# A change to a kernel

A Trainium2 kernel in raw Bass. Each change is traced through the code before it is run; then its result is given, and at the end why.

## The inputs

From the reference program:

~~~python
D_MODEL = 2048
BATCH = 1
SEQ = 256
DEPTH = 1
SSM_WIDTH = D_MODEL // 2
SSM_GROUP = 16
SSM_GROUPS = SSM_WIDTH // SSM_GROUP
SSM_STATE = 64
DT_MIN = 0.001
DT_MAX = 0.1
ATTN_HEADS = 8
HEAD_DIM = 128
ATTN_WIDTH = ATTN_HEADS * HEAD_DIM
MOBA_BLOCK = 256
MOBA_TOPK = 3
Q_BLOCK = 128
REL_BUCKETS = 32
REL_MAX_DIST = 128
D_FF = 4 * D_MODEL
N_MOD = 6
EPS = 1e-6
NEG_INF = -1e30
IN_WIDTH = SSM_WIDTH + 3 * ATTN_WIDTH + 2 * D_MODEL
NSA_WIDTH = D_MODEL // 2
NSA_HEADS = NSA_WIDTH // HEAD_DIM
NSA_KV_HEADS = max(1, NSA_HEADS // 4)
NSA_GROUP = NSA_HEADS // NSA_KV_HEADS
CMP_LEN = 32
CMP_STRIDE = 16
SLC_LEN = 64
N_SELECT = 16
FORCED_SCORE = 1e4
WINDOW = 512
WIN_BLOCK = 128
SLC_Q_CHUNK = 32
RNN_WIDTH = D_MODEL - NSA_WIDTH
RNN_BLOCKS = RNN_WIDTH // HEAD_DIM
RNN_BLOCK_DIM = RNN_WIDTH // RNN_BLOCKS
CONV_WIDTH = 4
LRU_C = 8.0
PEER_HEADS = 8
PEER_KEYS = 128
PEER_EXPERTS = PEER_KEYS * PEER_KEYS
PEER_TOPK = 16
PEER_DQ = 256
PEER_TOK_CHUNK = 128
ROPE_THETA = 10000.0
def setup_inputs(seed=0):
    out = dict(first_inputs(seed))
    for name, value in second_inputs(seed + 1).items():
        if name != "x":
            out[name + "_2"] = value
    return out
def setup_inputs(seed=0):
    import zlib
    import numpy as np
    out = dict(_drawn_inputs(seed))
    spreads = {}
    factors = {'rel_bias': 3.039,
     'norm_mix_g': 8.0,
     'ssm_a_re': 64.0,
     'ssm_a_im': 64.0,
     'ssm_log_dt': 64.0,
     'ssm_b_re': 64.0,
     'ssm_b_im': 64.0,
     'ssm_c_re': 64.0,
     'ssm_c_im': 64.0,
     'b_glu': 8.0,
     'norm_mlp_g': 5.101,
     'norm_mix_g_2': 6.627,
     'norm_ffn_g_2': 28.847,
     'q_norm_g_2': 8.0,
     'k_norm_g_2': 8.0,
     'cmp_pe_k_2': 185.983,
     'cmp_pe_v_2': 90.723,
     'gate_b_2': 6.156,
     'conv_b_2': 5.11,
     'lru_ba_2': 8.0,
     'lru_bi_2': 5.716,
     'out_g_attn_2': 58.659,
     'out_g_rnn_2': 67.644}
    for name, (base, spread) in spreads.items():
        noise = np.random.default_rng([zlib.crc32(name.encode()), seed]).standard_normal(out[name].shape)
        drawn = base * np.exp(spread * noise) if base else spread * noise
        out[name] = jnp.asarray(drawn.astype(out[name].dtype))
    for name, factor in factors.items():
        out[name] = (out[name] * factor).astype(out[name].dtype)
    return out
~~~

## The kernel

This version passes the check below. Parts that the changes do not touch are left out, as marked.

~~~python
from contextlib import ExitStack
import numpy as np
import concourse.bass as bass
from concourse import mybir
F32 = mybir.dt.float32
F32R = mybir.dt.float32r
I32 = mybir.dt.int32
U32 = mybir.dt.uint32
ALU = mybir.AluOpType
ACT = mybir.ActivationFunctionType
AX = mybir.AxisListType
P = 128
T = 256
D = 2048
DC = D // P
EPS = 1e-6
# ... lines 17 to 32 left out
PW = 1024
RAW, HI, AHEAD = 6, 4, 3
PAN = {}
# ... lines 36 to 42 left out
        PAN[name] = at
# ... lines 44 to 48 left out
def _heads():
    at = PAN["qkv"]
    for h in range(8):
# ... lines 52 to 56 left out
        if h == 0:
            first = at
# ... lines 59 to 66 left out
    for first, n in ((0, 16), (34, 8), (32, 1), (66, 2), (33, 1), (68, 16), (58, 8), (42, 16), (16, 16)):
# ... lines 68 to 70 left out
def _choice():
    wq, keys = PAN["wq"], PAN["keys"]
    ORDER[wq + 10:] = [keys, *range(wq + 10, wq + 32), keys, keys + 1]
    PAN["first_keys"], PAN["wq_rest"], PAN["keys"] = wq + 10, wq + 11, wq + 33
_choice()
STREAM = len(ORDER)
for _start in (PAN["u"], PAN["out"], PAN["ff"], PAN["xr"], PAN["out2"], PAN["wq"]):
# ... lines 78 to 83 stand in the diff
    def __init__(self, engine, semaphore):
        self.engine, self.semaphore, self.n = engine, semaphore, 0
    def __call__(self, instruction, wait=True):
# ... lines 87 to 90 left out
    def wait(self):
        self.engine.wait_ge(self.semaphore, self.n)
GRP = {}
FREED = []
def _groups():
    at, count = 0, {"a": 0, "d": 0, "f": 0}
    for name, n, by in (
        ("u", 8, "a"), ("head0", 3, "a"), ("glu", 8, "a"), ("heads", 21, "a"), ("merge", 16, "d"), ("out", 16, "d"),
        ("ff1_0", 16, "f"), ("ff2_0", 16, "d"), ("ff1_1", 16, "f"), ("ff2_1", 16, "d"),
        ("ff1_2", 16, "f"), ("ff2_2", 16, "d"), ("ff1_3", 16, "f"), ("ff2_3", 16, "d"),
        ("in2", 37, "a"), ("out2", 16, "d"), ("wq", 16, "d"),
    ):
        GRP[name] = at
        at += n
        for _ in range(n):
            count[by] += 1
            FREED.append(({"a": "freed_a", "d": "freed_d", "f": "fsum"}[by], count[by]))
_groups()
# ... lines 109 to 115 stand in the diff
IN2_PLACES = (*range(20, 28), 8, 9, 14, 15, *range(8), None, 10, 11, 12, 13, 16, 17, 18, 19, 28, 29, 30, 31)
def in2_bank(n):
    return n % 4 if n < 21 else n % 2
def in2_panel(n):
    for name, first, count in (("xg", 29, 8), ("ksw", 21, 8), ("gl", 20, 1), ("q", 13, 7), ("q0", 12, 1), ("kv", 8, 4)):
# ... lines 121 to 123 left out
BEATS = 48
# ... lines 125 to 128 left out
PICKS = 128
# ... lines 130 to 153 left out
    before = [r for r in range(q) if PLACES[r] == PLACES[q]]
# ... lines 155 to 179 left out
def _consts():
    at = 0
    for name, n in CON_N:
        CON[name] = (at, n)
        at += n
# ... lines 185 to 195 stand in the diff
def constants():
    out = np.zeros((P, CONSTS), np.float32)
# ... lines 198 to 214 left out
    add, mul = np.zeros((P, 2, 16), np.float32), np.zeros((P, 2, 16), np.float32)
# ... lines 216 to 235 left out
def build(nc, a):
    ctx = ExitStack()
    with ctx:
        def sb(name, shape, dt=F32):
            return ctx.enter_context(nc.sbuf_tensor(name, shape, dt))
        x_res = sb("x_res", [P, DC, T])
        cols = sb("cols", [P, COLS])
        con = sb("con", [P, CONSTS])
        ones = sb("ones", [P, P])
        mod = sb("mod", [P, 12 * DC])
        gain = sb("gain", [P, DC])
        rstd = sb("rstd", [P, 2, T])
        csil = sb("csil", [P, 2, DC])
        sg = sb("sg", [P, 4, T])
        mix = sb("mix", [P, 2, T])
        stat = sb("stat", [P, 5, 32])
        sp4 = sb("sp4", [P, 8])
        gate_t = sb("gate_t", [P, 2, 24])
        kcn = sb("kcn", [P, 32])
        kcn2 = sb("kcn2", [P, 32])
        kcr = sb("kcr", [P, 2, 32])
        vcx = sb("vcx", [P, 32])
# ... lines 258 to 263 stand in the diff
        raws = sb("raws", [P, RAW, PW])
        raw = [raws[:, i, :] for i in range(RAW)]
        a_raws = sb("a_raws", [P, HALVES, PW])
# ... lines 267 to 273 left out
        opa_hi, opa_lo = opa_both[:, :, 0, :], opa_both[:, :, 1, :]
        acts = sb("acts", [P, 32, T])
        tmp = acts[:, 16:32, :]
# ... lines 277 to 302 left out
        bias = [sg[:, h, :] if h < 2 else acts[:, 22 + h, :] for h in range(8)]
# ... lines 304 to 313 left out
        acc16 = a_acc[:, :, :].rearrange("p h (c t) -> p (h c) t", t=T)
        raw16 = a_raws[:, :, :].rearrange("p h (c t) -> p (h c) t", t=T)
        u_buf, r_buf = raw16[:, 0:8, :], raw16[:, 8:16, :]
# ... lines 317 to 344 left out
        ps = ctx.enter_context(nc.psum_tensor("ps", [P, 8, 512], F32))
        S = {n: ctx.enter_context(nc.semaphore("s_" + n)) for n in SEMS.split()}
# ... lines 347 to 349 left out
        def col(name, j=0, n=1):
            at = COL[name][0] + j
            return cols[:, at:at + n]
# ... lines 353 to 362 left out
        def modcol(v, n=DC, j=0):
            return mod[:, v * DC + j:v * DC + j + n]
# ... lines 365 to 429 left out
        def _(pe):
            def mm(out, lhs, rhs, start, stop):
                return nc.tensor.matmul(out, lhs, rhs, start=start, stop=stop)
            def panel(p, out, rhs, c0, first, last, ready=None):
# ... lines 434 to 441 stand in the diff
                m.then_inc(S["panel"], 1)
            def wide_panel(p, bank, both, c0, first, last, ready=None):
# ... lines 444 to 451 stand in the diff
                    m = mm(ps[:, bank, :], hi[:, b, :], both[:, c0 + b, :, :].rearrange("p x t -> p (x t)"),
                           first and b == 0, final)
                    if not final:
                        m = mm(ps[:, bank, 0:T], lo[:, b, :], both[:, c0 + b, 0, :], False, False)
                m.then_inc(S["panel"], 1)
            opa, opb = (opa_hi, opa_lo), (opb_hi, opb_lo)
            def linear(p0, g0, rhs, groups=16, ready=None, beat=None, swapped=False, sums=None, between=None,
                       both=None):
                def half(j, x):
                    if both is not None:
                        wide_panel(halves(p0, j, swapped)[x], j % 4, both, 8 * x, x == 0, x == 1,
                                   ready if j == 0 else None)
                        return
                    panel(halves(p0, j, swapped)[x], ps[:, j % 4, 0:T], rhs, 8 * x, x == 0, x == 1,
                          ready if j == 0 else None)
                for j in range(groups):
                    if g0 + j >= 4:
                        wait_freed(pe, g0 + j - 4)
                    half(j, 0)
                    if not (swapped and j < 4):
                        half(j, 1)
                    elif j == 3:
                        for i in range(4):
                            half(i, 1)
                    if between:
# ... lines 477 to 483 stand in the diff
                            sums(k)
# ... lines 485 to 490 stand in the diff
                        return None
                    if k == POOLED:
                        pe.wait_ge(S["part"], n)
                        mm(ps[:, 6, 0:T], ones[:, :], sum_t[:, 0, :], True, False)
                    pe.wait_ge(S["sq"], base + k + 1)
                    return mm(ps[:, 6, 0:T], ones[:, :], tmp[:, k, :], False, k == DC - 1)
                return add
# ... lines 498 to 514 left out
            def ada_sums(g):
                pe.wait_ge(S["adaf"], g + 2)
                pe.wait_ge(S["adacol"], g)
                fold_quarters(0, HALVES, True, True).then_inc(S["adaps"], 1)
# ... lines 519 to 528 left out
            def turn_rows(n, at, qc):
# ... lines 530 to 532 left out
                for kc in range(qc + 1):
                    m = nc.tensor.transpose(ps[:, 6 + n % 2, kc * P:(kc + 1) * P],
# ... lines 535 to 541 stand in the diff
            def direct_steps(q0, q1):
                for q in ON_PE:
# ... lines 544 to 572 left out
                m.then_inc(S["bt"], 1)
            def turn_next(j):
# ... lines 575 to 581 stand in the diff
            def drive(j):
                if j:
# ... lines 584 to 710 left out
            for n in range(1, 16):
                wait_freed(pe, GRP["merge"] + n - 2)
# ... lines 713 to 716 left out
                if n == 3:
                    pe.wait_ge(S["adacol"], 2)
# ... lines 719 to 732 stand in the diff
                panel(in2_panel(n) + x, ps[:, in2_bank(n), 0:T], opa, 8 * x, x == 0, x == 1)
            def group(n):
                part(n, 0)
                part(n, 1)
            def recurrent(r):
                p = PAN[f"lru{r}"]
                pe.wait_ge(S["lo"], p + 1)
# ... lines 740 to 877 left out
            for i in range(12):
                part(31 + i // 2, i % 2)
                if i == 0:
                    pe.wait_ge(S["ptct"], 4)
# ... lines 882 to 902 stand in the diff
                    panel(query_panel(j) + x, ps[:, j % 4, 0:T], opa, 8 * x, x == 0, x == 1)
            def turn_tokens(c):
                for b in range(4):
                    if c:
                        pe.wait_ge(S["hfc"], b + 1)
# ... lines 908 to 911 left out
            def key_scores(p, hps, c, b0):
                for hp in hps:
                    b = hp % 8
                    out = ps[:, b0 + hp // 4, (hp % 4) * P:(hp % 4 + 1) * P]
                    hi, lo = opb_hi[:, hp, c * P:(c + 1) * P], opb_lo[:, hp, c * P:(c + 1) * P]
# ... lines 917 to 959 left out
        def _(act):
# ... lines 961 to 970 left out
            def take(p0, n, dst, swapped=False, between=None):
                for j in range(n):
                    done = halves(p0, j, swapped)[1] + 1
                    split_to(done + AHEAD)
                    act.wait_ge(S["panel"], done)
                    nc.scalar.activation(dst(j), ps[:, j % 4, 0:T], ACT.Copy).then_inc(S["freed_a"], 1)
                    if between:
                        between(j)
            def keep_up(p0, n, swapped=False, square=None):
                for j in range(n):
                    split_to(halves(p0, j, swapped)[1] + 1 + AHEAD)
# ... lines 982 to 987 stand in the diff
                    wait_freed(act, group + k)
                    nc.scalar.activation(tmp[:, k, :], x_res[:, k, :], ACT.Square).then_inc(S["sq"], 1)
                return put
            def square_twice(group):
                def put(k):
                    wait_freed(act, group + k)
                    nc.scalar.activation(tmp[:, k, :], x_res[:, k, :], ACT.Square).then_inc(S["sq"], 1)
                    nc.scalar.activation(acts[:, k, :], x_res[:, k, :], ACT.Square,
                                         scale=col("norm_final_g", k)).then_inc(S["sq"], 1)
# ... lines 997 to 1000 left out
            def first_root():
                act.wait_ge(S["xload"], 16)
                for j in range(4):
                    s = slice(4 * j, 4 * j + 4)
# ... lines 1005 to 1023 stand in the diff
                    nk = P * (u // 2 % 2 + 1)
                    act.wait_ge(S["tp"], UNITS + u + 1)
                    if u >= 2:
                        act.wait_ge(S["pv"], UNITS + u - 1)
                    nc.scalar.activation(pt_buf[:, u % 2, 0:nk], ps[:, 6 + u % 2, 0:nk], ACT.Copy).then_inc(
                        S["ptc"], 1)
                if n < N2:
                    nk = P * (n // 2 % 2 + 1)
                    act.wait_ge(S["sm"], UNITS + n + 1)
                    nc.scalar.activation(p_buf[:, n % 4, 0:nk], p_buf[:, n % 4, 0:nk], ACT.Exp,
                                         bias=stat[:, 0, n:n + 1], scale=-1.0,
                                         accum_out=stat[:, 2, n:n + 1]).then_inc(S["ex"], 1)
            act.wait_ge(S["small"], 32)
            for b, name in enumerate(("c", "c_2")):
                nc.scalar.activation(csil[:, b, :], col(name, 0, DC), ACT.Sigmoid).then_inc(S["sigc"], 1)
            act.wait_ge(S["ang"], 1)
            for k in range(2):
                nc.scalar.activation(par(SI if k == 0 else CO), par(X1 if k == 0 else X2), ACT.Sin).then_inc(
# ... lines 1042 to 1048 stand in the diff
                                     ACT.Copy)
                nc.scalar.activation(ab_t[:, :, j, :], ps[:, 4 + j % 4, 2 * P:4 * P].rearrange("p (r s) -> p r s", r=2),
                                     ACT.Copy).then_inc(S["btc"], 1)
# ... lines 1052 to 1072 left out
            def head_exp(h):
                for qc in range(2):
                    u, nk = 2 * h + qc, P * (qc + 1)
                    act.wait_ge(S["sm"], u + 1)
                    nc.scalar.activation(prob[u % 4][:, 0:nk], prob[u % 4][:, 0:nk], ACT.Exp,
                                         bias=stat[:, 0, u:u + 1], scale=-1.0,
# ... lines 1079 to 1115 left out
            for n in range(16):
                base = PAN["merge"] + 6 * n
                for g in range(2):
                    split_to(base + 2 * g + 2 + AHEAD)
                    act.wait_ge(S["panel"], base + 2 * g + 2)
                    if g == 0:
                        wait_freed(act, GRP["merge"] + n - 2)
# ... lines 1123 to 1125 left out
                    for j in range(3):
                        merged_high(j)
# ... lines 1128 to 1134 stand in the diff
                    done, n = halves(PAN["ff"] + 64 * q, j, q == 0)[1] + 1, 16 * q + j
                    split_to(done + AHEAD)
                    act.wait_ge(S["panel"], done)
                    if n >= 2:
                        act.wait_ge(S["hid"], n - 1)
                    nc.scalar.activation(mix[:, n % 2, :], ps[:, j % 4, T:2 * T], ACT.Copy).then_inc(S["fhalf"], 1)
# ... lines 1141 to 1143 left out
            def square_hidden(n):
                act.wait_ge(S["fsum"], n + 1)
                link(nc.scalar.activation(mix[:, n % 2, :], mix[:, n % 2, :], ACT.Relu))
                link(nc.scalar.activation(mix[:, n % 2, :], mix[:, n % 2, :], ACT.Square))
                nc.scalar.activation(opb_hi[:, n % 16, :], mix[:, n % 2, :], ACT.Copy).then_inc(S["ffc"], 1)
# ... lines 1149 to 1156 stand in the diff
            def take_group(n):
                p = in2_panel(n)
                split_to(p + 2 + AHEAD)
                act.wait_ge(S["panel"], p + 2)
# ... lines 1161 to 1163 left out
            def gate_sigmoids(r, name, buf):
                act.wait_ge(S["panel"], PAN[f"lru{r}"] + 1)
                for k in range(8):
                    A(buf[:, k, :], ps[:, 4 + k // 2, (k % 2) * T:(k % 2 + 1) * T], ACT.Sigmoid,
                      bias=col(name, k)).then_inc(S["lsig"], 1)
# ... lines 1169 to 1230 left out
            for b in range(2):
                act.wait_ge(S["vtt2"], b + 1)
                for v in range(2):
                    ins = A(v_tok2[:, :, 2 * b + v, :], ps[:, 2 + 2 * b, 2 * v * P:2 * (v + 1) * P].rearrange(
# ... lines 1235 to 1244 left out
            for i in range(12):
# ... lines 1246 to 1253 left out
                if i == 10:
                    wait_freed(act, GRP["in2"] + 32)
                    A(acts[:, 28:32, :], acts[:, 28:32, :], ACT.Gelu).then_inc(S["lgel"], 1)
# ... lines 1257 to 1285 stand in the diff
                split_to(done + AHEAD)
                act.wait_ge(S["panel"], done)
                A(opb_hi[:, j, :], ps[:, j % 4, 0:T], ACT.Copy).then_inc(S["hid"], 1)
            def take_tokens(c):
                for b in range(4):
                    act.wait_ge(S["hft"], 4 * c + b + 1)
# ... lines 1292 to 1319 left out
            for c in range(2):
# ... lines 1321 to 1323 left out
                for i, k in enumerate(BY_PE):
# ... lines 1325 to 1328 left out
                    A(mix[:, i % 2, 0:P], ident, ACT.Identity,
                      scale=dots_t[:, c * PICKS + k:c * PICKS + k + 1]).then_inc(S["diag"], 1)
        @block.gpsimd
        def _(pool):
            link = Chain(pool, S["chain_p"])
            def load_a(q):
                if q >= EARLY + HALVES:
# ... lines 1336 to 1341 stand in the diff
            fr = par(FR).unsqueeze(2).broadcast_to([P, 32, 32])
            fi = par(FI).unsqueeze(2).broadcast_to([P, 32, 32])
# ... lines 1344 to 1362 left out
            for f in range(2):
# ... lines 1364 to 1366 left out
                for k in range(4 - f):
# ... lines 1368 to 1370 left out
                    c0, s0, c1, s1 = co[:, :, 0:m], si[:, :, 0:m], co[:, :, m:2 * m], si[:, :, m:2 * m]
# ... lines 1372 to 1403 left out
            def add_square(base, k, both):
# ... lines 1405 to 1408 left out
                for x in range(step):
                    src = tmp if x == 0 else acts
                    ins = TT(sum_t[:, x, :], src[:, 0, :] if k == 1 else sum_t[:, x, :], src[:, k, :], ALU.add)
# ... lines 1412 to 1418 left out
            for beat, base, both in ((0, 4, False), (128, 20, True)):
                for k in range(POOLED):
                    first = 64 * (3 + (beat + k) // BEATS) + beat_ada((beat + k) % BEATS)[0]
                    for q in range(loaded, min(first + HALVES, 64 * ADA_GROUPS)):
                        load_a(q)
                    loaded = max(loaded, min(first + HALVES, 64 * ADA_GROUPS))
                    if k == 1:
                        pool.wait_ge(S["ss"], 1 if beat == 0 else 2)
# ... lines 1427 to 1433 stand in the diff
                c, up, k = n // (2 * PICKS), n // PICKS % 2, n % PICKS
                slot, table, pick = SLOT[n], a["up"] if up else a["down"], c * PICKS + k
                if n in FIRST_OF:
                    pool.wait_ge(S["eix"], 1 + FIRST_OF[n])
                if n == FIRST:
                    pool.wait_ge(S["panel"], STREAM)
# ... lines 1440 to 1445 left out
        def _(dve):
            link = Chain(dve, S["chain_v"])
            V = nc.vector
            TT, TS, STT = V.tensor_tensor, V.tensor_scalar, V.scalar_tensor_tensor
# ... lines 1450 to 1483 left out
            def on_beat(b):
                g, at = 3 + b // BEATS, b % BEATS
                if b == 0:
                    ada_fold(0, HALVES, 64 * g - len(ON_PE))
                if b == 6 or b and at == 0:
                    ada_cols(g - 1)
                first, last = beat_ada(at)
                ada_steps(64 * g + first, 64 * g + last)
                if at == BEATS - 3:
                    ada_fold(0, HALVES, 64 * (g + 1) - len(ON_PE))
# ... lines 1494 to 1498 left out
            def norm_rows(beside):
# ... lines 1500 to 1503 left out
                for j in range(8):
                    beside(j)
                    s = slice(2 * j, 2 * j + 2)
                    TT(tmp[:, s, :], x_res[:, s, :], rstd[:, 1, :].unsqueeze(1).broadcast_to([P, 2, T]),
                       ALU.mult).then_inc(S["nt"], 1)
            def norm_gain(g_name, scale):
# ... lines 1510 to 1539 stand in the diff
                    dve.wait_ge(S["nh"], 8 + j + 1)
                    TT(opa_lo[:, s, :], tmp[:, s, :], opa_hi[:, s, :].bitcast(F32), ALU.subtract).then_inc(S["op"], 1)
            V.memset(mix[32:33, 1, 0:8], NEG).then_inc(S["init"], 1)
            V.memset(stat[:, :, :], 0.0).then_inc(S["init"], 1)
            for b, name in enumerate(("c", "c_2")):
                dve.wait_ge(S["sigc"], b + 1)
# ... lines 1546 to 1607 left out
            rest_to(2)
            ada_cols(0)
# ... lines 1610 to 1616 stand in the diff
                ar, ai_ = (par(i).unsqueeze(2).broadcast_to([P, 32, 32]) for i in (AR, AI))
                if part == 0:
# ... lines 1619 to 1782 left out
            for n in range(16):
# ... lines 1784 to 1798 left out
                for g in range(2):
                    dve.wait_ge(S["panel"], base + 5 + g)
                    dve.wait_ge(S["msig"], 2 * n + g + 1)
                    TT(mix[:, g, :], sg[:, 2 * (n % 2) + g, :], ps[:, 4 * (n % 2) + 2 + g, 0:T], ALU.mult).then_inc(
                        S["mterm"], 1)
# ... lines 1804 to 1823 stand in the diff
                    S["hid"], 1)
            for q in range(4):
                for j in range(16):
# ... lines 1827 to 1829 left out
                    TT(mix[:, n % 2, :], mix[:, n % 2, :], ps[:, j % 4, 0:T], ALU.add).then_inc(S["fsum"], 1)
                    if j:
# ... lines 1832 to 1850 stand in the diff
                    rest_to(PAN["xr"] + k // 4 + AHEAD + 1)
                link(STT(x_res[:, k, :], x_res[:, k, :], col("norm_final_g", k), rstd[:, 1, :], ALU.mult, ALU.mult),
                     wait=False)
            link.wait()
            def conv(half):
# ... lines 1856 to 1867 left out
                ins = TT(opb_lo[:, d_, :], u_buf[:, s_, :], opb_hi[:, d_, :].bitcast(F32), ALU.subtract)
# ... lines 1869 to 2021 left out
            for i in range(12):
# ... lines 2023 to 2040 left out
                elif i < 11:
                    scan(i - 9)
# ... lines 2043 to 2061 stand in the diff
                    ins = STT(y, y, col("out_g_2", k), rstd[:, i // 4, :], ALU.mult, ALU.mult)
                    if k % 2 == 0:
                        link(ins, wait=False)
                    else:
                        link.wait()
                        ins.then_inc(S["yy"], 1)
            def y_low(i):
                dve.wait_ge(S["yhi"], i + 1)
# ... lines 2070 to 2087 stand in the diff
                    y_low(i - 1)
# ... lines 2089 to 2098 stand in the diff
                    for u in range(units):
                        link(V.max(values[:, u, s8_], src[:, u, :]), wait=False)
                    link.wait()
                    for u in range(units):
                        link(V.max_index(indices[:, u, s8_], values[:, u, s8_], src[:, u, :]), wait=False)
# ... lines 2104 to 2248 left out
    q, kc, vc, ks, vs, kw, vw, gl, xr, xg = np.split(
        w2, np.cumsum([1024, 256, 256, 256, 256, 256, 256, 24, 1024]), axis=1)
# ... lines 2251 to 2263 left out
    ada = np.stack([g["w_ada"][0], g["ada_w_2"][0]])
    ada = ada.reshape(2, DC, P, 3, HALVES, PW).transpose(0, 3, 1, 4, 2, 5).reshape(-1, P, PW)
# ... lines 2266 to 2306 left out
~~~

## The check

Each version is built for the chip and then run in the instruction-level simulator with its race detector on. The run must end, and the outputs must be finite and agree with the reference within bounds. A version can fail by a data race, a semaphore race, a deadlock, NaN or inf, wrong values, a read of memory that it has not written, or a refusal by the build. The simulator fills memory that was never written with NaN and refuses most reads of bytes that still belong to an earlier tile.

## Change 1, to the kernel above

~~~diff
--- before.py
+++ after.py
@@ -78,6 +78,8 @@
     ORDER[_start:_start + 8] = [_start + i for i in (0, 2, 4, 6, 1, 3, 5, 7)]
 def query_panel(j):
     return PAN["wq"] + 2 * j if j < 5 else PAN["wq_rest"] + 2 * (j - 5)
+def by(n):
+    return {c: c // n for c in range(0, 16, n)}
 def halves(p0, j, swapped):
     return (p0 + j, p0 + 4 + j) if swapped and j < 4 else (p0 + 2 * j, p0 + 2 * j + 1)
 class Chain:
@@ -109,7 +111,10 @@
 def head_group(h):
     return GRP["head0"] if h == 0 else GRP["heads"] + 3 * (h - 1)
 ADA_GROUPS, HALVES = 6, 4
-POOLED = 13
+POOLED = 15
+FINE = 8
+STARTS = {c: c if c < FINE else FINE + (c - FINE) // 2 for c in (*range(FINE), *range(FINE, 16, 2))}
+PIECES = len(STARTS)
 SC = float(P) ** -0.5
 TWO_PI = (6.28125, 0.0019350051879882812, 3.0199159819e-07)
 SQUARES = (8, 9, 14, 15, 16, 17, 18, 19)
@@ -185,11 +190,11 @@
     return at
 CONSTS = _consts()
 SEMS = """
-small xload rload bload land0 land1 land2 land3 land4 land5 aland0 aland1 aland2 aland3 aland4 aland5 bland0 bland1 bland2 bland3 hi lo panel freed_a freed_d init sigc csl ada adan adaf part
+small xload rload bload land0 land1 land2 land3 land4 land5 aland0 aland1 aland2 aland3 aland4 aland5 bland0 bland1 bland2 bland3 hi lo panel freed_a freed_d init sigc csl ada adan adaf part ypart rsq
 adaps adacol sq ss mean rs nt nh op chain_v chain_p chain_a par ang sin bf ab k0 k0c bt btc cs cx vmm wdone prod
 ymm yadd yg ghi glo gmul msig mterm hid fhalf fsum ffc line_ps line line_out bias vt vtc sc sm ex pn tp ptc pv ov
 uop gn zsq zss zmean zrs zy zsw zrot blkd lsig lsq lgel gsig rnn kcc ksq kss kmean krs kcd vcc vctp vctc
-vtt2 vtc2 gtt gtc csc cmx cex cpn cpt ptct ysq yss ymean yrs yy yhi yop hft hfc scc eix g1 gg used
+vtt2 vtc2 gtt gtc csc cmx cex cpn cpt ptct ysq yss yrs yy yhi yop hft hfc scc eix g1 gg used
 gat0 gat1 gat2 gat3 gat4 gat5 gat6 gat7
 gat8 gat9 gat10 gat11 gat12 gat13 used_p wgt gel diag padd tout xout store
 """
@@ -258,6 +263,7 @@
         cs = sb("cs", [P, 3, 16])
         fold_t = sb("fold_t", [P, P])
         sum_t = sb("sum_t", [P, 2, T])
+        eps_t = sb("eps_t", [P, 1])
         with ExitStack() as over:
             raws_r = over.enter_context(nc.sbuf_tensor("raws_r", [P, RAW, 8, P], F32R))
         w_lo = [raws_r[:, i, :, :] for i in range(RAW)]
@@ -434,8 +440,8 @@
                 hi, lo = w_hi[p % HI], w_lo[p % RAW]
                 pe.wait_ge(S["lo"], p + 1)
                 for b in range(8):
-                    if ready and (c0 + b) % ready[2] == 0:
-                        pe.wait_ge(S[ready[0]], ready[1] + (c0 + b) // ready[2] + 1)
+                    if ready and c0 + b in ready[2]:
+                        pe.wait_ge(S[ready[0]], ready[1] + ready[2][c0 + b] + 1)
                     mm(out, hi[:, b, :], rhs[0][:, c0 + b, :], first and b == 0, False)
                     mm(out, hi[:, b, :], rhs[1][:, c0 + b, :], False, False)
                     m = mm(out, lo[:, b, :], rhs[0][:, c0 + b, :], False, last and b == 7)
@@ -444,8 +450,8 @@
                 hi, lo = w_hi[p % HI], w_lo[p % RAW]
                 pe.wait_ge(S["lo"], p + 1)
                 for b in range(8):
-                    if ready and (c0 + b) % ready[2] == 0:
-                        pe.wait_ge(S[ready[0]], ready[1] + (c0 + b) // ready[2] + 1)
+                    if ready and c0 + b in ready[2]:
+                        pe.wait_ge(S[ready[0]], ready[1] + ready[2][c0 + b] + 1)
                     final = last and b == 7
                     if final:
                         mm(ps[:, bank, 0:T], lo[:, b, :], both[:, c0 + b, 0, :], False, False)
@@ -477,7 +483,7 @@
                         between(j)
                     if beat == 0 and j == 5:
                         ada_sums(2)
-                    if beat is not None and (beat + j) % BEATS == BEATS - 1:
+                    if beat is not None and (beat + j) % BEATS == BEATS - 1 and j < groups - 1:
                         ada_sums(3 + (beat + j) // BEATS)
                     if sums and (j >= 5 if swapped else j >= 2):
                         for k in range(4) if swapped and j == 5 else (j - 2,):
@@ -485,6 +491,8 @@
                 if sums:
                     sums(groups - 2)
                     sums(groups - 1).then_inc(S["ss"], 1)
+                if beat is not None and (beat + groups) % BEATS == 0:
+                    ada_sums(2 + (beat + groups) // BEATS)
             def plain_sums(base, n):
                 def add(k):
                     if k < POOLED:
@@ -535,7 +543,7 @@
                                             p_buf[:, n % 4, kc * P:(kc + 1) * P], ident)
                 m.then_inc(S["tp"], 1)
             pe.wait_ge(S["small"], 32)
-            pe.wait_ge(S["init"], 3)
+            pe.wait_ge(S["init"], 4)
             pe.wait_ge(S["rload"], 16)
             mm(ps[0:8, 5, 0:384], rel_b, con[0:33, CON["bucket"][0]:CON["bucket"][0] + 384], True, True).then_inc(
                 S["line_ps"], 1)
@@ -575,7 +583,7 @@
                 if j >= 4:
                     turn_b(2 * j - 8)
                     turn_b(2 * j - 7)
-            linear(PAN["u"], GRP["u"], opa, 8, ready=("op", 0, 2), swapped=True, between=turn_next)
+            linear(PAN["u"], GRP["u"], opa, 8, ready=("op", 0, by(2)), swapped=True, between=turn_next)
             for g in range(8):
                 wait_freed(pe, GRP["u"] + g)
             pe.wait_ge(S["btc"], 8)
@@ -719,14 +727,14 @@
                 for g in range(2):
                     merge_term(n, g)
             wait_freed(pe, GRP["out"] - 2)
-            linear(PAN["out"], GRP["out"], opa, ready=("op", 16, 4), beat=0, swapped=True, sums=plain_sums(4, 1),
+            linear(PAN["out"], GRP["out"], opa, ready=("op", 16, by(4)), beat=0, swapped=True, sums=plain_sums(4, 1),
                    both=opa_both)
             for q in range(4):
-                linear(PAN["ff"] + 64 * q, GRP[f"ff1_{q}"], opa, ready=("op", 20, 2), beat=16 + 32 * q, swapped=q == 0,
+                linear(PAN["ff"] + 64 * q, GRP[f"ff1_{q}"], opa, ready=("op", 20, STARTS), beat=16 + 32 * q, swapped=q == 0,
                        both=opa_both)
-                linear(PAN["ff"] + 64 * q + 32, GRP[f"ff2_{q}"], opb, ready=("hid", 16 * q, 1),
+                linear(PAN["ff"] + 64 * q + 32, GRP[f"ff2_{q}"], opb, ready=("hid", 16 * q, by(1)),
                        beat=32 + 32 * q, sums=double_sums(20, 2) if q == 3 else None, both=opb_both)
-            linear(PAN["xr"], GRP["in2"], opa, 8, ready=("op", 28, 2), swapped=True)
+            linear(PAN["xr"], GRP["in2"], opa, 8, ready=("op", 20 + PIECES, STARTS), swapped=True)
             def part(n, x):
                 if x == 0:
                     wait_freed(pe, GRP["in2"] + (n - 4 if n < 21 else n - 2))
@@ -882,21 +890,22 @@
                     pe.wait_ge(S["vtc2"], 2)
                 for n in range(3 * i, 3 * i + 3):
                     attend(n)
-            def attended_sums(k):
-                pe.wait_ge(S["ysq"], k + 1)
-                return mm(ps[:, 4, 0:T], ones[:, :], acts[:, SQUARES[k], :], k == 0, k == 7)
             pe.wait_ge(S["sm"], UNITS + 32)
-            for k in range(7):
-                attended_sums(k)
             attend(36)
-            attended_sums(7).then_inc(S["yss"], 1)
-            pe.wait_ge(S["ysq"], 9)
+            pe.wait_ge(S["ypart"], 1)
+            mm(ps[:, 4, 0:T], ones[:, :], sum_t[:, 1, :], True, False)
+            pe.wait_ge(S["ysq"], 8)
+            mm(ps[:, 4, 0:T], ones[:, :], acts[:, SQUARES[7], :], False, True).then_inc(S["yss"], 1)
             for k in range(8):
+                if k == 0:
+                    pe.wait_ge(S["rsq"], 1)
+                if k == 4:
+                    pe.wait_ge(S["ysq"], 9)
                 m = mm(ps[:, 5, 0:T], ones[:, :], r_buf[:, k, :], k == 0, k == 7)
             m.then_inc(S["yss"], 1)
-            linear(PAN["out2"], GRP["out2"], opb, ready=("yop", 0, 2), swapped=True, sums=plain_sums(52, 3),
+            linear(PAN["out2"], GRP["out2"], opb, ready=("yop", 0, by(2)), swapped=True, sums=plain_sums(52, 3),
                    both=opb_both)
-            linear(PAN["wq"], GRP["wq"], opa, groups=4, ready=("op", 36, 2), swapped=True)
+            linear(PAN["wq"], GRP["wq"], opa, groups=4, ready=("op", 20 + 2 * PIECES, STARTS), swapped=True)
             def query(j):
                 wait_freed(pe, GRP["wq"] + j - 4)
                 for x in range(2):
@@ -982,6 +991,7 @@
                     if square and j:
                         square(j - 1)
                 if square:
+                    ready_root()
                     square(n - 1)
             def square_row(group):
                 def put(k):
@@ -1005,19 +1015,33 @@
                     nc.scalar.activation(tmp[:, s, :], x_res[:, s, :], ACT.Square).then_inc(S["sq"], 1)
                 act.wait_ge(S["mean"], 1)
                 inverse_root(rstd[:, 1, :], rstd[:, 0, :]).then_inc(S["rs"], 1)
+            def piece(c0, c1, shift):
+                for k in range(c0, c1):
+                    link(nc.scalar.activation(tmp[:, k, :], tmp[:, k, :], ACT.Identity, bias=shift[:, k:k + 1],
+                                              scale=gain[:, k:k + 1]), wait=False)
+                link.wait()
+                nc.scalar.activation(opa_hi[:, c0:c1, :], tmp[:, c0:c1, :], ACT.Copy).then_inc(S["nh"], 1)
+            def first_operand(shift):
+                act.wait_ge(S["init"], 4)
+                act.wait_ge(S["gn"], 1)
+                for j in range(8):
+                    act.wait_ge(S["nt"], j + 1)
+                    piece(2 * j, 2 * j + 2, shift)
             def operand(n, shift):
                 act.wait_ge(S["gn"], n + 1)
-                for j in range(8):
-                    act.wait_ge(S["nt"], 8 * n + j + 1)
-                    for k in range(2 * j, 2 * j + 2):
-                        link(nc.scalar.activation(tmp[:, k, :], tmp[:, k, :], ACT.Identity, bias=shift[:, k:k + 1],
-                                                  scale=gain[:, k:k + 1]), wait=False)
-                    link.wait()
-                    s = slice(2 * j, 2 * j + 2)
-                    nc.scalar.activation(opa_hi[:, s, :], tmp[:, s, :], ACT.Copy).then_inc(S["nh"], 1)
-            def root(n, out, x):
-                act.wait_ge(S["mean"], n)
-                nc.scalar.activation(out, x, ACT.Sqrt).then_inc(S["rs"], 1)
+                for c, i in STARTS.items():
+                    act.wait_ge(S["nt"], 8 + PIECES * (n - 1) + i + 1)
+                    if c < FINE and c % 2 == 0:
+                        nc.scalar.activation(opa_hi[:, c, :], tmp[:, c, :], ACT.Identity,
+                                             bias=shift[:, c:c + 1]).then_inc(S["nh"], 1)
+                    else:
+                        piece(c, c + (1 if c < FINE else 2), shift)
+            def ready_root():
+                link(nc.scalar.activation(stat[:, 4, 0:1], eps_t[:, 0:1], ACT.Abs_reciprocal_sqrt), wait=False)
+            def row_root(ss):
+                act.wait_ge(S["ss"], ss)
+                nc.scalar.activation(rstd[:, 1, :], ps[:, 6, 0:T], ACT.Abs_reciprocal_sqrt, bias=eps_t[:, 0:1],
+                                     scale=1.0 / D).then_inc(S["rs"], 1)
             def attend(n):
                 if 4 <= n < N2 + 4:
                     u = n - 4
@@ -1042,7 +1066,7 @@
                     S["sin"], 1)
             first_root()
             split_to(PAN["u"] + HI)
-            operand(0, modcol(0))
+            first_operand(modcol(0))
             def copy_turned(j):
                 act.wait_ge(S["bt"], j + 1)
                 nc.scalar.activation(b_t[:, :, j, :], ps[:, 4 + j % 4, 0:2 * P].rearrange("p (r s) -> p r s", r=2),
@@ -1128,7 +1152,7 @@
                 split_to(base + 6 + AHEAD)
             merged_high(3)
             keep_up(PAN["out"], 16, True, square_row(GRP["out"]))
-            root(2, rstd[:, 1, :], rstd[:, 0, :])
+            row_root(2)
             operand(1, modcol(3))
             def hidden(q):
                 for j in range(16):
@@ -1149,8 +1173,9 @@
             for q in range(4):
                 hidden(q)
                 keep_up(PAN["ff"] + 64 * q + 32, 16, False, square_twice(GRP["ff2_3"]) if q == 3 else None)
-            root(3, rstd[:, 1, :], rstd[:, 0, :])
-            root(4, sg[:, 1, :], sg[:, 0, :])
+            row_root(3)
+            act.wait_ge(S["mean"], 2)
+            nc.scalar.activation(sg[:, 1, :], sg[:, 0, :], ACT.Abs_reciprocal_sqrt, scale=1.0 / D).then_inc(S["rs"], 1)
             operand(2, modcol(6))
             A = nc.scalar.activation
             take(PAN["xr"], 8, lambda j: acts[:, 20 + j, :], True)
@@ -1257,29 +1282,30 @@
             wait_freed(act, GRP["in2"] + 36)
             A(acc16[:, 0:4, :], acc16[:, 0:4, :], ACT.Gelu).then_inc(S["lgel"], 1)
             square_head(7)
-            link(A(stat[:, 4, 0:1], stat[:, 0, 0:1], ACT.Sqrt, scale=0.0), wait=False)
+            ready_root()
             split_to(PAN["out2"] + AHEAD)
             def y_root(x):
-                act.wait_ge(S["ymean"], x + 1)
-                A(rstd[:, x, :], mix[:, x, :], ACT.Sqrt).then_inc(S["yrs"], 1)
+                act.wait_ge(S["yss"], x + 1)
+                A(rstd[:, x, :], ps[:, 4 + x, 0:T], ACT.Abs_reciprocal_sqrt, bias=eps_t[:, 0:1],
+                  scale=1.0 / 1024).then_inc(S["yrs"], 1)
             def y_high(i):
                 act.wait_ge(S["yy"], i + 1)
                 s = slice(2 * i, 2 * i + 2)
                 A(opb_hi[:, s, :], acts[:, s, :] if i < 4 else u_buf[:, 2 * i - 8:2 * i - 6, :], ACT.Copy).then_inc(
                     S["yhi"], 1)
             y_root(0)
-            act.wait_ge(S["rnn"], 1)
-            A(r_buf, u_buf, ACT.Square).then_inc(S["ysq"], 1)
-            for i in range(2):
+            act.wait_ge(S["rnn"], 2)
+            A(r_buf[:, 4:8, :], u_buf[:, 4:8, :], ACT.Square).then_inc(S["ysq"], 1)
+            for i in range(4):
                 y_high(i)
             y_root(1)
-            for i in range(2, 6):
+            for i in range(4, 6):
                 y_high(i)
             split_to(PAN["out2"] + AHEAD + 1)
             for i in range(6, 8):
                 y_high(i)
             keep_up(PAN["out2"], 16, True, square_row(GRP["out2"]))
-            root(5, rstd[:, 1, :], rstd[:, 0, :])
+            row_root(4)
             operand(3, modcol(9))
             def take_query(j):
                 done = halves(PAN["wq"], j, True)[1] + 1 if j < 4 else query_panel(j) + 2
@@ -1336,6 +1362,7 @@
                     pool.wait_ge(S["ada"], q - HALVES + 1 - len(ON_PE))
                 pool.dma_start(a_raw[q % HALVES], a["ada"][q]).then_inc(bland[q % HALVES], 16)
             nc.gpsimd.memset(ones[:, :], 1.0).then_inc(S["init"], 1)
+            nc.gpsimd.memset(eps_t[:, :], EPS).then_inc(S["init"], 1)
             pool.wait_ge(S["par"], 1)
             TT = nc.gpsimd.tensor_tensor
             pool.wait_ge(S["bload"], 16)
@@ -1427,7 +1454,16 @@
                     add_square(base, k, both)
             for q in range(loaded, 64 * ADA_GROUPS):
                 load_a(q)
-            pool.wait_ge(S["ss"], 3)
+            for k in range(1, 7):
+                pool.wait_ge(S["ysq"], k + 1)
+                first = acts[:, SQUARES[0], :] if k == 1 else sum_t[:, 1, :]
+                ins = TT(sum_t[:, 1, :], first, acts[:, SQUARES[k], :], ALU.add)
+                if k < 6:
+                    link(ins)
+                else:
+                    ins.then_inc(S["ypart"], 1)
+            pool.wait_ge(S["rnn"], 1)
+            TT(r_buf[:, 0:4, :], u_buf[:, 0:4, :], u_buf[:, 0:4, :], ALU.mult).then_inc(S["rsq"], 1)
             for k in range(POOLED):
                 add_square(52, k, False)
             for n in range(4 * PICKS):
@@ -1510,30 +1546,48 @@
                 return STT(gain[:, :], scale, 1.0, col(g_name, 0, DC), ALU.add, ALU.mult)
             def row_root(n, ss):
                 dve.wait_ge(S["ss"], ss)
-                TS(rstd[:, 0, :], ps[:, 6, 0:T], 1.0 / D, EPS, ALU.mult, ALU.add).then_inc(S["mean"], 1)
+                link(TS(rstd[:, 0, :], ps[:, 6, 0:T], 1.0 / D, EPS, ALU.mult, ALU.add))
                 dve.wait_ge(S["rs"], n)
-                link(V.reciprocal(rstd[:, 1, :], rstd[:, 1, :]))
-                refine(rstd[:, 1, :], rstd[:, 0, :])
-            def operand(n, r):
-                def low(j):
-                    low_piece(n, j)
-                for j in range(8):
-                    s = slice(2 * j, 2 * j + 2)
-                    TT(tmp[:, s, :], x_res[:, s, :], r.unsqueeze(1).broadcast_to([P, 2, T]), ALU.mult).then_inc(
-                        S["nt"], 1)
-                    if j >= 2:
-                        low(j - 2)
-                low(6)
-                low(7)
-            def low_piece(n, j):
+                newton(rstd[:, 1, :], rstd[:, 0, :], sg[:, 2, :])
+            def operand(n, r, shift):
+                def low(c, i):
+                    dve.wait_ge(S["nh"], 12 + PIECES * (n - 1) + i + 1)
+                    s = slice(c, c + (1 if c < FINE else 2))
+                    hi = opa_hi[:, s, :].bitcast(F32)
+                    if c < FINE and c % 2 == 0:
+                        m = STT(opa_lo[:, c, :], tmp[:, c, :], shift[:, c:c + 1], opa_hi[:, c, :].bitcast(F32),
+                                ALU.add, ALU.subtract)
+                    else:
+                        m = TT(opa_lo[:, s, :], tmp[:, s, :], hi, ALU.subtract)
+                    m.then_inc(S["op"], 1)
+                dve.wait_ge(S["gn"], n + 1)
+                pieces = list(STARTS.items())
+                for c, i in pieces:
+                    if c < FINE and c % 2 == 0:
+                        m = STT(tmp[:, c, :], x_res[:, c, :], gain[:, c:c + 1], r, ALU.mult, ALU.mult)
+                    elif c < FINE:
+                        m = TT(tmp[:, c, :], x_res[:, c, :], r, ALU.mult)
+                    else:
+                        m = TT(tmp[:, c:c + 2, :], x_res[:, c:c + 2, :], r.unsqueeze(1).broadcast_to([P, 2, T]),
+                               ALU.mult)
+                    m.then_inc(S["nt"], 1)
+                    if i >= 2:
+                        low(*pieces[i - 2])
+                low(*pieces[-2])
+                low(*pieces[-1])
+            def low_piece(j):
                 s = slice(2 * j, 2 * j + 2)
-                dve.wait_ge(S["nh"], 8 * n + (4 if n else 0) + j + 1)
+                dve.wait_ge(S["nh"], j + 1)
                 TT(opa_lo[:, s, :], tmp[:, s, :], opa_hi[:, s, :].bitcast(F32), ALU.subtract).then_inc(S["op"], 1)
             def refine(r, mean):
                 link(TT(mean, mean, r, ALU.mult))
                 link(TT(mean, mean, r, ALU.mult))
                 link(TS(mean, mean, -0.5, 1.5, ALU.mult, ALU.add))
                 link(TT(r, r, mean, ALU.mult))
+            def newton(r, mean, t, scale=1.0):
+                link(STT(t, r, -0.5 * scale, r, ALU.mult, ALU.mult))
+                link(TT(t, t, mean, ALU.mult))
+                link(STT(r, t, 1.5, r, ALU.add, ALU.mult))
             def operand_lo(j0, j1):
                 for j in range(j0, j1):
                     s = slice(4 * j, 4 * j + 4)
@@ -1610,7 +1664,7 @@
             dve.wait_ge(S["adacol"], 1)
             norm_gain("norm_mix_g", modcol(1)).then_inc(S["gn"], 1)
             for j in range(8):
-                low_piece(0, j)
+                low_piece(j)
                 if j % 2:
                     rest_to(3 + j // 2)
             def step_on(out, x, part):
@@ -1804,20 +1858,27 @@
                 dve.wait_ge(S["mterm"], 2 * n + 2)
                 TT(acts[:, 16 + n, :], mix[:, 0, :], mix[:, 1, :], ALU.add).then_inc(S["freed_d"], 1)
             operand_lo(3, 4)
-            def add_gated(p0, gate, beat=None, swapped=False):
+            def add_gated(p0, gate, beat=None, swapped=False, late=None):
                 for j in range(16):
+                    if late and j == 14:
+                        late()
                     done = halves(p0, j, swapped)[1] + 1
                     rest_to(done + AHEAD)
                     dve.wait_ge(S["panel"], done)
                     link(STT(x_res[:, j, :], ps[:, j % 4, 0:T], modcol(gate, 1, j), x_res[:, j, :], ALU.mult, ALU.add))
                     STT(x_res[:, j, :], ps[:, j % 4, T:2 * T], modcol(gate, 1, j), x_res[:, j, :], ALU.mult,
                         ALU.add).then_inc(S["freed_d"], 1)
-                    if beat is not None:
+                    if beat is not None and (beat or j < 15):
                         on_beat(beat + j)
-            add_gated(PAN["out"], 2, 0, True)
-            norm_gain("norm_mlp_g", modcol(4)).then_inc(S["gn"], 1)
+            def next_gain(g_name, scale):
+                return lambda: norm_gain(g_name, scale).then_inc(S["gn"], 1)
+            def final_gain():
+                link(norm_gain("norm_mix_g_2", modcol(7)))
+                TT(gain[:, :], gain[:, :], col("norm_final_g", 0, DC), ALU.mult).then_inc(S["gn"], 1)
+            add_gated(PAN["out"], 2, 0, True, next_gain("norm_mlp_g", modcol(4)))
             row_root(2, 2)
-            operand(1, rstd[:, 1, :])
+            operand(1, rstd[:, 1, :], modcol(3))
+            on_beat(15)
             def hidden_lo(n):
                 dve.wait_ge(S["ffc"], n + 1)
                 TT(opb_lo[:, n % 16, :], mix[:, n % 2, :], opb_hi[:, n % 16, :].bitcast(F32), ALU.subtract).then_inc(
@@ -1832,19 +1893,16 @@
                         hidden_lo(n - 1)
                     on_beat(16 + 32 * q + j)
                 hidden_lo(16 * q + 15)
-                add_gated(PAN["ff"] + 64 * q + 32, 5, 32 + 32 * q)
-            link(norm_gain("norm_mix_g_2", modcol(7)))
-            TT(gain[:, :], gain[:, :], col("norm_final_g", 0, DC), ALU.mult).then_inc(S["gn"], 1)
-            row_root(3, 3)
+                add_gated(PAN["ff"] + 64 * q + 32, 5, 32 + 32 * q, False, final_gain if q == 3 else None)
             mean3, root3 = sg[:, 0, :], sg[:, 1, :]
-            link(TT(mean3, rstd[:, 1, :], rstd[:, 1, :], ALU.mult))
-            link(STT(mean3, ps[:, 5, 0:T], 1.0 / D, mean3, ALU.mult, ALU.mult))
-            TS(mean3, mean3, EPS, None, ALU.add).then_inc(S["mean"], 1)
+            dve.wait_ge(S["ss"], 3)
+            link(TS(rstd[:, 0, :], ps[:, 6, 0:T], 1.0 / D, EPS, ALU.mult, ALU.add))
+            STT(mean3, rstd[:, 0, :], D * EPS, ps[:, 5, 0:T], ALU.mult, ALU.add).then_inc(S["mean"], 1)
+            dve.wait_ge(S["mean"], 2)
             dve.wait_ge(S["rs"], 4)
-            link(V.reciprocal(root3, root3))
-            refine(root3, mean3)
-            link(TT(root3, root3, rstd[:, 1, :], ALU.mult))
-            operand(2, root3)
+            newton(root3, mean3, sg[:, 2, :], 1.0 / D)
+            operand(2, root3, modcol(6))
+            newton(rstd[:, 1, :], rstd[:, 0, :], sg[:, 2, :])
             ada_cols(5)
             for k in range(DC):
                 if k % 4 == 0:
@@ -2043,19 +2101,15 @@
                 else:
                     link.wait()
                     dve.wait_ge(S["lgel"], 1)
-                    link(TT(u_buf[:, 0:4, :], u_buf[:, 0:4, :], acts[:, 28:32, :], ALU.mult), wait=False)
+                    TT(u_buf[:, 0:4, :], u_buf[:, 0:4, :], acts[:, 28:32, :], ALU.mult).then_inc(S["rnn"], 1)
             take_out(15)
             dve.wait_ge(S["lgel"], 2)
-            link(TT(u_buf[:, 4:8, :], u_buf[:, 4:8, :], acc16[:, 0:4, :], ALU.mult))
-            link.wait()
-            V.tensor_copy(stat[:, 4, 1:2], stat[:, 0, 0:1]).then_inc(S["rnn"], 1)
-            def y_mean(x):
+            TT(u_buf[:, 4:8, :], u_buf[:, 4:8, :], acc16[:, 0:4, :], ALU.mult).then_inc(S["rnn"], 1)
+            def y_root(x):
                 dve.wait_ge(S["yss"], x + 1)
-                TS(mix[:, x, :], ps[:, 4 + x, 0:T], 1.0 / 1024, EPS, ALU.mult, ALU.add).then_inc(S["ymean"], 1)
-            def y_root(x):
+                link(TS(mix[:, x, :], ps[:, 4 + x, 0:T], 1.0 / 1024, EPS, ALU.mult, ALU.add))
                 dve.wait_ge(S["yrs"], x + 1)
-                link(V.reciprocal(rstd[:, x, :], rstd[:, x, :]))
-                refine(rstd[:, x, :], mix[:, x, :])
+                newton(rstd[:, x, :], mix[:, x, :], sg[:, 2, :])
             def y_scale(i):
                 for k in range(2 * i, 2 * i + 2):
                     y = acts[:, k, :] if k < 8 else u_buf[:, k - 8, :]
@@ -2070,18 +2124,17 @@
                 s = slice(2 * i, 2 * i + 2)
                 TT(opb_lo[:, s, :], acts[:, s, :] if i < 4 else u_buf[:, 2 * i - 8:2 * i - 6, :],
                    opb_hi[:, s, :].bitcast(F32), ALU.subtract).then_inc(S["yop"], 1)
-            y_mean(0)
             y_root(0)
             y_scale(0)
             y_scale(1)
             y_low(0)
-            y_mean(1)
             y_scale(2)
             y_low(1)
             y_scale(3)
             y_low(2)
+            y_low(3)
             y_root(1)
-            y_low(3)
+            dve.wait_ge(S["rnn"], 2)
             for i in range(4, 8):
                 y_scale(i)
                 if i > 4:
@@ -2089,10 +2142,9 @@
                 if i == 6:
                     rest_to(PAN["out2"] + AHEAD + 1)
             y_low(7)
-            add_gated(PAN["out2"], 8, None, True)
-            norm_gain("norm_ffn_g_2", modcol(10)).then_inc(S["gn"], 1)
+            add_gated(PAN["out2"], 8, None, True, next_gain("norm_ffn_g_2", modcol(10)))
             row_root(5, 4)
-            operand(3, rstd[:, 1, :])
+            operand(3, rstd[:, 1, :], modcol(9))
             def best16(units, src, values, indices):
                 for r in range(2):
                     s8_ = slice(8 * r, 8 * r + 8)
~~~

### Trace

1. The diff in order.
- `by(n)` is a new helper. `POOLED` goes 13 to 15. `STARTS` maps pieces 0..7 to 0..7 and chunks 8, 10, 12, 14 to 8..11, so `PIECES` = 12.
- Semaphores `ypart` and `rsq` are added, `ymean` goes. `eps_t` [P,1] is new and Pool memsets it (`init` now reaches 4).
- `panel`, `wide_panel` and the `linear` calls take a dict of wait points. `ada_sums` at a group end moves behind the `ss` increment.
- The y sums use `sum_t[:, 1, :]` from Pool in bank 4 and a split `r_buf` in bank 5.
- ACT: `row_root`, `y_root` read PSUM banks 6, 4, 5 directly with `Abs_reciprocal_sqrt`; the operand is in 12 pieces.
- Pool: six adds, then squares of `u_buf[:, 0:4]`.
- DVE: `newton` with `sg[:, 2, :]`, a new `operand`, gains moved to j == 14, `on_beat(15)` postponed, `rnn` raised twice.

2. Piece counts. `nt`: `norm_rows` gives 8, so operand n waits from 8 + 12(n-1) + i + 1: 9..20, 21..32, 33..44. `nh`: 8 first, 4 from `merged_high`, then DVE waits 12 + 12(n-1) + i + 1: 13..24, then 25..36, 37..48. `op`: 20 stands before operand 1 in the old constants. New bases are 20, 20+12 = 32 and 20+24 = 44, matching `20 + PIECES` and `20 + 2 * PIECES`. `linear` j=0, x=0 waits at c = 0..7, x=1 at 8, 10, 12, 14, the last for base+12. Under `swapped`, `half(0, 1)` still passes `ready`. Closed.

3. Arithmetic of even pieces. `tmp = x*gain*r`; ACT writes `tmp + shift` rounded into `opa_hi`; DVE writes `(tmp + shift) - hi`. Odd and wide pieces have ACT put the affine result back into `tmp`, and DVE subtracts after `nh`. Both match the old value. Is the DVE read of its own `tmp` exposed? `nh` rises only after ACT waited for `nt`, which fires on completion of the DVE write. Closed.

4. `gain` and `mod`. Is `modcol(4)` ready at j=14 of `out`? One ada group carries two mods, so mods 4 and 5 are group 2, and `if b == 6 ...: ada_cols(g - 1)` runs at j=6 with g=3. Mod 7 is group 3, whose columns come at beat 48. Mod 10 is group 5, from `ada_cols(5)` before the last phase. Old readers of `gain` on ACT ended before DVE passed its `nh` waits. `gn` reaches 2, 3, 4 and the waits are n+1 = 2, 3, 4.

5. Does postponing `on_beat(15)` lock the ada stream? `(beat or j < 15)` with beat 0 skips only j=15. Pool at k=14 loads up to first(14)+3, and its waits need steps before beat 14, which DVE did at `on_beat(13)`. The PE wait on `part` therefore does not need beat 15. Later loads happen in Pool's second loop, each waiting on `ada`. `operand(1)` needs only ACT and PE. No cycle.

6. `ada_sums` relocation. (beat+16) % 48 == 0 at beats 32, 80, 128, giving groups 3, 4, 5, equal to the old 3 + 47//48 = 3, 3 + 95//48 = 4, 5. At 128 it now follows `ss`, so DVE waiting on `ss` 3 does not need it. The bank of `fold_quarters` is left out.

7. `POOLED` = 15. `plain_sums`: k = 0..14 return None, k = 15 issues the start matmul on `sum_t`, then the k = 15 one with stop, and returns it for `.then_inc(S["ss"], 1)`. `double_sums` and the tail of `add_square` are left out.

8. Root counts. `rs`: first 1, `row_root(2)` 2, `row_root(3)` 3, sg 4, `row_root(4)` 5. DVE waits 2, 4, 5. `mean`: 1, then the STT gives 2, which ACT awaits. `newton`: t = -0.5·s·r²·mean, r = (t+1.5)·r, correct. For the double norm, the old root is 1/sqrt(S5/D + EPS·mean). The new one uses D·EPS·mean + S5 with scale 1/D, identical. `rstd[:, 1, :]` is refined after `operand(2)` and before the final norm reads it.

9. PSUM bank 6. ACT: `act.wait_ge(S["ss"], ss)` then reads `ps[:, 6, 0:T]`. DVE: `dve.wait_ge(S["ss"], ss)` then TS reads the same bytes. Nothing orders the two, and likewise for banks 4 and 5 in `y_root`. The Trainium skill (PSUM) says two different engines reading one bank and quadrant at once collide, reads against reads included. On silicon this is a fault. Whether the simulator's detector treats two reads as a conflict is not shown; no bytes change, so a write/read race does not arise. This stays open as the main risk.

10. Attended sums. Pool k=1 waits `ysq` 2, adds squares 0 and 1; k=6 waits 7 and raises `ypart`. Each add below k=6 is linked. PE waits `ypart`, starts bank 4, then adds square 7 after `ysq` 8. `attend(36)` now comes first, and head 7's square depends on it, so no cycle. Is `sum_t[:, 1, :]` free? The last reader was PE before `ss` 3; ACT waited for that before any `ysq`. That also covers the removed `pool.wait_ge(S["ss"], 3)`. Squares 4..7 lie in `tmp` 0..3, overwritten by `square_row` only after ACT passed `yss`, which follows `ypart`.

11. Recurrent half. DVE runs `link.wait()`, then writes `u_buf[:, 0:4]` with `rnn` 1; Pool squares it into `r_buf[:, 0:4]`. `rnn` 2 lets ACT square 4..7. PE waits `rsq` 1 at k=0 and `ysq` 9 at k=4. DVE rescales `u_buf` only after `yss` 2, hence after both reads. ACT does `y_high(0..3)` before `y_root(1)`, and DVE's `y_low(3)` needs `yhi` 4 before its own `y_root(1)`; the orders agree. Other waits on `rnn` may sit in omitted lines.

12. `eps_t` and `ready_root`. ACT waits `init` 4 in `first_operand` before any use. `stat[:, 4, 0:1]` was already the dummy target. ACT reading PSUM with a [P,1] bias is legal. The Trainium skill warns about `Rsqrt` accuracy and does not speak of `Abs_reciprocal_sqrt`; a Newton step follows. The listed semaphores total about 155. `eps_t` adds a few bytes. It precedes both `raws_r` and `raws`, so their overlay stays aligned.

13. `sg[:, 2, :]` as scratch. Merge's sigmoids into it ended before `out`; in the in2 and y phases printed lines show no other user, and the rest is left out.

14. Weighing. Counts, orders and formulas close. The riskiest new access is the simultaneous ACT and DVE read of bank 6 after `ss`; both are reads, ordered after PE's `sums(groups - 1).then_inc(S["ss"], 1)`, so the data are right. The forecast is a pass, with a bank-conflict report as the leading alternative.

Verdict before the run: it passes the check (chance of passing: 70 in 100).

### Result

The version failed with a data race.

~~~text
PsumBankConflict: PSUM bank conflict (core 0): Activation READ(ps) and the earlier DVE READ(ps) both use PSUM bank 6, partitions 0-31, and nothing orders them: the earlier instruction is DVE instruction #908 and engine Activation is only synchronized with DVE instructions through #907.
Prior Instruction I-24741 : DVE TensorScalarPtr wait:S[s_ss]>=2 out=[dt.float32@rstd_set:[[512, 128], [1, 256]]] in=[dt.float32@ps_set+3072:[[4096, 128], [1, 256]], 0.00048828125, 0.000001] op0=AluOpType.mult reverse0=False op1=AluOpType.add reverse1=False apply_transpose=False is_tensor_scalar_addr=False is_scalar_tensor_tensor=False is_tensor_tensor_scan=False negate_second_output=False  update:S[s_chain_v]++1
Current Instruction I-17213 : ACT Activation wait:S[s_ss]>=2 out=[dt.float32@rstd_set+256:[[512, 128], [1, 256]]] in=[dt.float32@ps_set+3072:[[4096, 128], [1, 256]], dt.float32@eps_t_set:[[1, 128], [1, 1]], 0.00048828125, 0] func=ActivationFunctionType.Abs_reciprocal_sqrt  update:S[s_rs]++1
~~~

## Trying a fix

Step 9 found this fault: DVE #908, TensorScalarPtr, and the Abs_reciprocal_sqrt Activation both read bank 6 after s_ss>=2. A repair must order them; DVE already awaits `rs`, so its read can follow that wait. The ss 3 root and both `y_root` readings need the same.

~~~diff
--- before.py
+++ after.py
@@ -1547,6 +1547,6 @@
             def row_root(n, ss):
                 dve.wait_ge(S["ss"], ss)
+                dve.wait_ge(S["rs"], n)
                 link(TS(rstd[:, 0, :], ps[:, 6, 0:T], 1.0 / D, EPS, ALU.mult, ALU.add))
-                dve.wait_ge(S["rs"], n)
                 newton(rstd[:, 1, :], rstd[:, 0, :], sg[:, 2, :])
             def operand(n, r, shift):
@@ -1897,4 +1897,5 @@
             mean3, root3 = sg[:, 0, :], sg[:, 1, :]
             dve.wait_ge(S["ss"], 3)
+            dve.wait_ge(S["rs"], 3)
             link(TS(rstd[:, 0, :], ps[:, 6, 0:T], 1.0 / D, EPS, ALU.mult, ALU.add))
             STT(mean3, rstd[:, 0, :], D * EPS, ps[:, 5, 0:T], ALU.mult, ALU.add).then_inc(S["mean"], 1)
@@ -2108,6 +2109,6 @@
             def y_root(x):
                 dve.wait_ge(S["yss"], x + 1)
+                dve.wait_ge(S["yrs"], x + 1)
                 link(TS(mix[:, x, :], ps[:, 4 + x, 0:T], 1.0 / 1024, EPS, ALU.mult, ALU.add))
-                dve.wait_ge(S["yrs"], x + 1)
                 newton(rstd[:, x, :], mix[:, x, :], sg[:, 2, :])
             def y_scale(i):
~~~

Each ACT root raises `rs` or `yrs` on completion, and DVE now reads that bank only afterwards. ACT needs only `ss` or `yss` for these roots; `rs` 3 precedes its wait for `mean` 2, so no cycle arises. No count or buffer changes. What remains is a fault that the stop at bank 6 hid, likely in left-out bank or buffer uses such as `fold_quarters`, which keeps the chance below certainty. Chance of passing: 77 in 100.

The patched version passed the check.

The pass confirms that making DVE wait for `rs` or `yrs` before its PSUM reads clears the check; the patched version was not run on a chip. It cures the fault, and no hunk was tested alone. Given up is the overlap of DVE's mean with ACT's root at these norms. ACT could instead wait for DVE's read, as the old `root` did with `act.wait_ge(S["mean"], n)`. "Likely in left-out bank or buffer uses" was a guess; no second fault showed.

## Why change 1 failed

The deciding rule is in the Trainium skill's PSUM page: two different engines on one bank and quadrant at once collide, reads included. That page measured error 1004 and mostly wrong data for overlapping ScalarE and VectorE reads, so a chip is exposed when the two overlap. Before the change only DVE read these sums; ACT's `root` waited for `mean` and read `rstd[:, 0, :]` in SBUF, and `y_root` read `mix` after `ymean`.

The trace in hindsight. Step 9 found the exact pair, quoted both waits, and even cited "reads against reads included". It then left the case open with "Whether the simulator's detector treats two reads as a conflict is not shown". The result settles that: it is reported and counts as a data race. The cited rule already made the pair a fault on the chip, so it should have weighed against a forecast of a pass.

Step 14 is false in "both are reads ... so the data are right". Ordering both readers after PE's increment does not order them against each other, and the PSUM page says colliding readers mostly get wrong data.

Step 8 counted `rs` and `mean` correctly, but DVE's `rs` waits come after its TS, and ACT's wait for `mean` 2 comes after its own read in `row_root(3)`, so they give no order for the two reads. The same gap in `y_root` on banks 4 and 5, noted in step 9, is closed in the patched version. The trace named no separate second fault, and the run showed none.

To carry over. When a change lets ScalarE read a PSUM bank and quadrant that VectorE also reads, look for waits that order one read after the other, directly or through a chain of other instructions. A shared wait on TensorE's increment is not enough, because reads of one bank and quadrant by two engines at the same time collide too.
